# A change to a kernel

A Trainium2 kernel in raw Bass. Each change is traced through the code before it is run; then its result is given, and at the end why.

## The inputs

From the reference program:

~~~python
D_MODEL = 1024
BATCH = 1
SEQ = 1024
DEPTH = 1
DEC_BATCH = 8
DEC_SEQ = 8
PAST_LEN = 4096
PAGE_SIZE = 128
MLA_HEADS = 8
NOPE_DIM = 64
ROPE_DIM = 32
V_DIM = 64
Q_LORA = 384
KV_LORA = 256
MLA_WIDTH = MLA_HEADS * V_DIM
MLA_SCALE = (NOPE_DIM + ROPE_DIM) ** -0.5
ROPE_THETA = 10000.0
Q_BLOCK = 128
CONV_DIM = D_MODEL // 2
CONV_WIDTH = 3
MEM_LEN = 256
X_HEADS = 4
X_HEAD_DIM = 128
X_WIDTH = X_HEADS * X_HEAD_DIM
X_SCALE = X_HEAD_DIM ** -0.5
N_BRANCH = 3
NORM_EPS = 1e-6
DEEPNORM_ALPHA = (2 * DEPTH) ** 0.25
DEEPNORM_BETA = (8 * DEPTH) ** -0.25
NEG_INF = -1e30
SPLIT_SIZES = (Q_LORA, KV_LORA, ROPE_DIM, MLA_WIDTH,
               CONV_DIM, CONV_DIM, CONV_DIM, CONV_DIM,
               X_WIDTH, X_WIDTH, N_BRANCH * D_MODEL)
IN_COLS = int(sum(SPLIT_SIZES))
SPLIT_POINTS = tuple(int(v) for v in np.cumsum(SPLIT_SIZES)[:-1])
kernel_name = "hybrid_mla_shortconv_memxattn_step"
~~~

The reference program's inputs, by name, type and shape:

~~~text
x_prompt: float32 [1, 1024, 1024]
x_sample: float32 [8, 8, 1024]
mem_prompt: float32 [1, 256, 1024]
cache_ckv: float32 [1, 320, 128, 256]
cache_kr: float32 [1, 320, 128, 32]
cache_conv: float32 [1, 8, 2, 512]
cache_mem_k: float32 [1, 8, 256, 4, 128]
cache_mem_v: float32 [1, 8, 256, 4, 128]
page_table: int32 [8, 32]
w_in: float32 [1, 1024, 7328]
q_norm_g: float32 [1, 384]
kv_norm_g: float32 [1, 256]
w_uq: float32 [1, 384, 768]
w_uk: float32 [1, 256, 8, 64]
w_uv: float32 [1, 256, 8, 64]
conv_w: float32 [1, 3, 512]
w_mk: float32 [1, 1024, 512]
w_mv: float32 [1, 1024, 512]
w_p_mla: float32 [1, 512, 1024]
w_p_conv: float32 [1, 512, 1024]
w_p_x: float32 [1, 512, 1024]
w_o: float32 [1, 1024, 1024]
ln_g: float32 [1, 1024]
ln_b: float32 [1, 1024]
~~~

## The kernel

This version passes the check below. Parts that the changes do not touch are left out, as marked.

~~~python
from contextlib import ExitStack
import numpy as np
import concourse.bass as bass
from concourse import mybir
F32 = mybir.dt.float32
F32R = mybir.dt.float32r
I32 = mybir.dt.int32
ALU = mybir.AluOpType
ACT = mybir.ActivationFunctionType
AX = mybir.AxisListType.X
P = 128
BANK = 512
# ... lines 13 to 15 left out
SEQ, DECB, DECS, MEM = 1024, 8, 8, 256
CONV_W = 3
NS = DECB * DECS
T = SEQ + NS
NPT = SEQ // P
NT = NPT + 1
PAST, PAGE = 4096, 128
NPAGES = PAST // PAGE
H, NOPE, ROPE, VD = 8, 64, 32, 64
QK = NOPE + ROPE
HALF = ROPE // 2
QL, KVL = 384, 256
QT, CT = QL // P, KVL // P
MLAW, CONVD, XH, XD = H * VD, D // 2, 4, 128
XW = XH * XD
LAT = QL + KVL + ROPE
# ... lines 32 to 35 left out
NEG = -1e30
# ... lines 37 to 65 left out
def project_latents(nc, ps, a, k, at):
# ... lines 67 to 76 left out
    k["uq"], k["ukv"] = m("p2_uq", [P, QT, H * QK]), m("p2_kv", [P, 2, CT, H * VD])
# ... lines 78 to 86 left out
    assert w_at + 4 * (2 * QT * H * QK + 4 * CT * H * VD) <= w_at + 8 * KT * LAT
    m = Map(nc, w_at)
    k["uqh"], k["uql"] = m("p2_uqh", [P, QT, H * QK], F32R), m("p2_uql", [P, QT, H * QK], F32R)
    k["kvh"], k["kvl"] = m("p2_kvh", [P, 2, CT, H * VD], F32R), m("p2_kvl", [P, 2, CT, H * VD], F32R)
# ... lines 91 to 96 left out
    krt, krs = m("p2_krt", [P, NT, ROPE]), m("p2_krs", [P, NT, ROPE])
    k["kr"] = m("p2_kr", [P, NT, ROPE])
# ... lines 99 to 108 left out
    def t_place(n):
        return (n % (NGR // 2)) // 2, n // (NGR // 2), slice(n % 2 * GW, (n % 2 + 1) * GW)
    w_in = a["w_in"][0]
    with ExitStack() as c:
# ... lines 113 to 118 left out
        blank = f32(wlq[:, KT - 1, 0:BANK])
# ... lines 120 to 130 left out
        def _(sp):
# ... lines 132 to 140 left out
            def t_store(n):
                z, _ = t_set(n)
                kt, pp, cols = t_place(n)
                cols = slice(pp * PW + cols.start, pp * PW + cols.stop)
# ... lines 145 to 147 left out
            def b_store(n):
                blk, part, pp = n // 4, n // 2 % 2, n % 2
                kh, th = ((0, 0), (1, 0), (1, 1))[blk]
                tiles = -((2 * pp + th + 1) * -PW // P)
                sp.wait_ge((xh_done, xl_done)[part], tiles)
                src = (xh, xl)[part][:, kh * KH:(kh + 1) * KH, (2 * pp + th) * PW:(2 * pp + th + 1) * PW]
# ... lines 154 to 202 left out
        def _(pe):
            def turn(i):
# ... lines 205 to 218 left out
            def latents(i, chunks):
                r, b = rows(i), 4 + 2 * (i % 2)
                tok = slice(i * P, i * P + r)
# ... lines 222 to 226 left out
                for t in chunks:
# ... lines 228 to 236 left out
                    for n, (out, x, w) in enumerate(products):
                        on = dict(start=(t == 0 and n == 0), stop=(t == KT - 1 and n == len(products) - 1),
                                  skip_group_check=(i == NT - 1))
# ... lines 240 to 249 left out
            turn(0)
            turn(1)
            latents(0, [0])
            idle_products(1)
            for t in range(KT):
# ... lines 255 to 257 left out
                if t == 3 or t == 5:
                    turn(2 + (t - 3) // 2)
            for i in range(2, NT):
                latents(i, range(KT))
                if i + 2 < NT:
                    turn(i + 2)
# ... lines 264 to 267 left out
            for h in range(XH):
                for n, (t0, tn) in enumerate(PIECES):
# ... lines 270 to 272 left out
                    wc = slice(h * P, (h + 1) * P)
# ... lines 274 to 335 left out
        def _(dve):
# ... lines 337 to 342 left out
            def x_lo(i):
# ... lines 344 to 346 left out
                tok = slice(i * P, i * P + r)
# ... lines 348 to 350 left out
            def make(n):
# ... lines 352 to 356 left out
                elif n < 4:
# ... lines 358 to 424 left out
            for tt, r in ((slice(0, NPT), P), (slice(NPT, NT), NS)):
                dve.tensor_tensor(krt[0:r, tt], raw[0:r, tt], k["cos"][0:r, tt], ALU.mult)
                dve.tensor_tensor(krs[0:r, tt, 0:HALF], raw[0:r, tt, HALF:ROPE], k["sin"][0:r, tt, 0:HALF], ALU.mult)
                dve.tensor_tensor(krs[0:r, tt, HALF:ROPE], raw[0:r, tt, 0:HALF], k["sin"][0:r, tt, HALF:ROPE],
# ... lines 429 to 437 left out
        def _(pool):
            for u in range(NW):
                hi, lo, t = halves(u)
                pool.wait_ge(wh_done, u + 1)
                mine = slice(0, CUT if u < KT else XW)
# ... lines 443 to 449 left out
def key_ends(k, u):
    cols = slice(u // 4 * BANK, (u // 4 + 1) * BANK)
    _, _, kh, kl = k["split"]
    return k["kT"][:, u % 4, cols], kh[0:NOPE, 0, cols], kl[0:NOPE, 0, cols]
def key_bank(u):
    return 7 if u == 7 else 6
def keys_product(pe, ps, k, u):
    tokens = slice(u // 4 * BANK, (u // 4 + 1) * BANK)
    pair = slice(u % 4 * P, (u % 4 + 1) * P)
    for t in range(CT):
        for n, (w, x) in enumerate(((k["kvh"], k["gh"]), (k["kvl"], k["gh"]), (k["kvh"], k["gl"]))):
            last = pe.matmul(ps[:, key_bank(u), :], w[:, 0, t, pair], x[:, t, tokens],
                             start=(t == 0 and n == 0), stop=(t == CT - 1 and n == 2))
    last.then_inc(k["k_done"], 1)
def keep_keys(nc, ps, k, u):
    nc.scalar.wait_ge(k["k_done"], u + 1)
    return nc.scalar.activation(key_ends(k, u)[0], ps[:, key_bank(u), :], ACT.Copy).then_inc(k["k_kept"], 1)
def make_qkv(nc, ps, a, k, at, block):
    uqh, uql, kvh, kvl, kr, tok = k["uqh"], k["uql"], k["kvh"], k["kvl"], k["kr"], k["tok"]
    assert at <= k["qkv_at"] - 4 * (2 * QT * H * QK + 4 * CT * H * VD)
    ch = Map(nc, at)("p2_ch", [P, 2, QT, P], F32R)
    m = Map(nc, k["qkv_low"])
    t1, t2 = m("p2_t1", [P, H, ROPE]), m("p2_t2", [P, H, ROPE])
    cl = m("p2_cl", [P, 2, QT, P], F32R)
    assert m.at <= k["high"]
    gh, gl = k["gh"], Map(nc, k["qkv_at"])("p2_gl", [P, CT, SEQ], F32R)
    k["gl"] = gl
    m = Map(nc, k["qkv_at"] + 2 * 4 * 2 * (QT + CT) * P)
    qh, ql = m("p3_qh", [QK, 2, SEQ], F32R), m("p3_ql", [QK, 2, SEQ], F32R)
    kh, kl = m("p3_kh", [QK, 2, SEQ], F32R), m("p3_kl", [QK, 2, SEQ], F32R)
    k["split"] = qh, ql, kh, kl
    k["split_at"] = k["qkv_at"] + 2 * 4 * 2 * (QT + CT) * P
# ... lines 482 to 484 left out
    with ExitStack() as c:
# ... lines 486 to 489 left out
        q_kept, k_kept, v_kept = sem("q_kept"), sem("k_kept"), sem("v_kept")
        k |= {"k_done": k_done, "k_kept": k_kept, "v_kept": v_kept, "qkv_turned": turned}
# ... lines 492 to 495 left out
        def head_ends(n):
            part = HEAD_PARTS[n]
            cols = slice((part % 2) * BANK, (part % 2 + 1) * BANK)
            bank = (2, 3, 0, 1)[n]
            if part < 2:
                return ps[0:QK, bank, :], [qh[:, 0, cols]], [ql[:, 0, cols]]
            return (ps[0:ROPE, bank, :], [kh[NOPE:QK, s, cols] for s in range(2)],
                    [kl[NOPE:QK, s, cols] for s in range(2)])
# ... lines 504 to 513 left out
        def _(pe):
            def turn(p):
# ... lines 516 to 520 left out
                for t in range(QT + CT):
# ... lines 522 to 524 left out
                if i == NPT:
                    last = pe.transpose(ps[0:ROPE, 2 * s + 1, CT * P:CT * P + r], kr[0:r, i, :], k["ident"][0:r, 0:r])
                last.then_inc(turned, 1)
            def queries(p):
# ... lines 529 to 533 left out
                for half in range(2):
                    cols = slice(half * 4 * QK, (half + 1) * 4 * QK)
                    for t in range(QT):
# ... lines 537 to 542 left out
                        for n, (out, x, w) in enumerate(products):
                            last = pe.matmul(ps[0:out, (4 if p else 6) + half, 0:4 * QK], x, w[:, t, cols],
                                             start=(t == 0 and n == 0), stop=(t == QT - 1 and n == len(products) - 1),
                                             skip_group_check=(p == 0))
                last.then_inc(q_done, 1)
            def values(p):
# ... lines 549 to 552 left out
                tokens = slice((p - 1) * P, p * P)
                for t in range(CT):
                    for n, (x, w) in enumerate(((gh, kvh), (gh, kvl), (gl, kvh))):
                        last = pe.matmul(ps[:, 7, :], x[:, t, tokens], w[:, 1, t, :],
                                         start=(t == 0 and n == 0), stop=(t == CT - 1 and n == 2))
                last.then_inc(v_done, 1)
            def keys(u):
                if u:
                    pe.wait_ge(k_kept, u)
# ... lines 562 to 573 left out
            turn(0)
            for p in range(LAST):
                turn(p + 1)
# ... lines 577 to 591 left out
        def _(act):
            def hi(p):
# ... lines 594 to 599 left out
                c1 = ps[:, 2 * s + 1, 0:CT * P].rearrange("p (t w) -> p t w", w=P)
# ... lines 601 to 603 left out
                else:
                    nc.scalar.activation(k["cnT"][:, :, :], c1[:, :, 0:r], ACT.Copy)
                    last = nc.scalar.activation(k["krT"][:, :], ps[0:ROPE, 2 * s + 1, CT * P:CT * P + r], ACT.Copy)
                last.then_inc(ch_done, 1)
            def keep_q(p):
# ... lines 609 to 611 left out
                if p == 0:
                    for half in range(2):
                        cols = slice(half * 4 * QK, (half + 1) * 4 * QK)
# ... lines 615 to 620 left out
                for half in range(2):
                    cols = slice(half * 4 * QK, (half + 1) * 4 * QK)
# ... lines 623 to 657 left out
        def _(dve):
            def lo(p):
# ... lines 660 to 664 left out
                c1 = ps[:, 2 * s + 1, 0:CT * P].rearrange("p (t w) -> p t w", w=P)
                low = cl[:, s, :, 0:r] if p else ch[:, s, :, NS:2 * NS]
                last = dve.tensor_tensor(low, c0[:, :, 0:r], f32(ch[:, s, :, 0:r]), ALU.subtract)
                if p:
                    tokens = slice((p - 1) * P, p * P)
                    last = dve.tensor_tensor(gl[:, :, tokens], c1, f32(gh[:, :, tokens]), ALU.subtract)
                last.then_inc(cl_done, 1)
            def rope(p):
                i = order[p]
                r = rows(i)
                if p == 0:
                    dve.wait_ge(q_low_kept, 1)
                    for half in range(2):
                        cols = slice(half * 4 * QK, (half + 1) * 4 * QK)
# ... lines 679 to 685 left out
                cos = k["cos"][0:r, i, :].unsqueeze(1).broadcast_to([r, H, ROPE])
                sin = k["sin"][0:r, i, :].unsqueeze(1).broadcast_to([r, H, ROPE])
                dve.tensor_tensor(t1[0:r], qr, cos, ALU.mult)
                dve.tensor_tensor(t2[0:r, :, 0:HALF], qr[:, :, HALF:ROPE], sin[:, :, 0:HALF], ALU.mult)
                dve.tensor_tensor(t2[0:r, :, HALF:ROPE], qr[:, :, 0:HALF], sin[:, :, HALF:ROPE], ALU.mult).then_inc(q_rope, 1)
# ... lines 691 to 715 left out
def prompt_attention(nc, ps, a, k, at, block):
# ... lines 717 to 719 left out
    m = Map(nc, at)
    qh, ql, kh, kl = k["split"]
    PR, PT, LAG = 8, 4, 3
    QB = 2 * P
    pr = m("p3_pr", [P, PR, SEQ])
    pt = m("p3_pt", [P, PT, BANK])
    low = m("p3_low", [VD, 2, QB])
    nmax, tot, rec = m("p3_nmax", [P, PR]), m("p3_tot", [P, PR]), m("p3_rec", [P, PR])
    assert m.at <= k["split_at"]
    blocks = [(h, j) for h in range(H) for j in BLOCKS]
    NB = len(blocks)
    units = [(h, 2 * j + e) for h, j in blocks for e in range(2)]
    NU = len(units)
    n_chunks = lambda n: units[n][1] // 4 + 1
    BANKS = (0, 2, 0, 1, 2, 0, 2, 3)
    bank_of = lambda n: BANKS[n % NPT]
    after = lambda n: n - (2, 2, 2, 3, 3, 2, 2, 3)[n % NPT]
# ... lines 737 to 743 stand in the diff
            return []
        return [[("chunk", g - g % 4 + b, m) for b, m in pair] for pair in PAIRS[g % 4]]
    def chunks(g):
        return [item for pair in pairs(g) for item in pair]
    by_pe = lambda g: [item for item in turns(g) if item[2] < 2]
    ring = []
    for g in range(NB + LAG):
        ring += chunks(g - LAG)[:2] + by_pe(g) + chunks(g - LAG)[2:]
    place = {r: p for p, r in enumerate(ring)}
    chunk_no = {r: c for c, r in enumerate([r for r in ring if r[0] == "chunk"])}
    turn_no = {r: c for c, r in enumerate([r for g in range(NB) for r in turns(g)])}
    block_end = [place[("chunk", g, j)] + 1 for g, (_, j) in enumerate(blocks)]
    def members(item):
        _, g, m = item
        h, j = blocks[g]
        both = [(2 * m, 0), (2 * m, 1), (2 * m + 1, 0), (2 * m + 1, 1)]
        return both if m < j else [both[0], both[1], both[3]]
    with ExitStack() as c:
# ... lines 762 to 768 left out
        k_kept, v_kept = k["k_kept"], k["v_kept"]
        def wait_out(eng, item):
            if item[0] == "turn":
                eng.wait_ge(lo_done, turn_no[item] + 1)
            else:
                eng.wait_ge((pt_act, pt_dve)[chunk_no[item] % 2], chunk_no[item] // 2 + 1)
        def turn_ends(item):
            _, n, part = item
            cols = slice((part % 2) * BANK, (part % 2 + 1) * BANK)
            if part < 2:
                return ps[0:QK, 4 + place[item] % 2, :], qh[:, n % 2, cols], ql[:, n % 2, cols]
            raw = k["kT"][n % 2 * NOPE:(n % 2 + 1) * NOPE, n // 2, cols]
            return raw, kh[0:NOPE, n % 2, cols], kl[0:NOPE, n % 2, cols]
# ... lines 782 to 786 left out
            sp.wait_ge(k["qkv_turned"], NT)
            sp.dma_start(k["mem"][:, :, :], a["mem_prompt"][0].rearrange("(t p) d -> p t d", p=P)).then_inc(mem_in, 16)
            sp.dma_start(k["w_mk"][:, :, :], a["w_mk"][0].rearrange("(t p) n -> p t n", p=P)).then_inc(w_mk_in, 16)
            sp.wait_ge(mem_in, 16)
            sp.wait_ge(w_mk_in, 16)
        @block.tensor
        def _(pe):
            def turn(item):
                _, n, part = item
                p = place[item]
                if p >= 2:
                    wait_out(pe, ring[p - 2])
                for j in range(4):
                    i = (part % 2) * 4 + j
                    src = k["q"][:, i, n * QK:(n + 1) * QK]
                    last = pe.transpose(ps[0:QK, 4 + p % 2, j * P:(j + 1) * P], src, k["ident"][:, :])
                last.then_inc(turned, 1)
            def turn_probs(item):
                _, g, m = item
                p = place[item]
                wait_out(pe, ring[p - 2])
                if m == 0:
                    pe.wait_ge(normed, 2 * g + 2)
                for x, (kt, e) in enumerate(members(item)):
                    last = pe.transpose(ps[:, 4 + p % 2, x * P:(x + 1) * P],
                                        pr[:, (2 * g + e) % PR, kt * P:(kt + 1) * P], k["ident"][:, :])
                last.then_inc(turned, 1)
            def scores(n):
                h, i = units[n]
                s, b = h % 2, bank_of(n)
                if h and n % NPT == 0:
                    pe.wait_ge(lo_done, 4 * h - 1)
                elif h and n % NPT == 2:
                    pe.wait_ge(lo_done, 4 * h)
                if n >= 2:
                    pe.wait_ge(exped, after(n) + 1)
                elif n == 0:
                    pe.wait_ge(k["h_low"], len(HEAD_PARTS))
                    pe.wait_ge(k["first_low"], 2)
                q = slice(i * P, (i + 1) * P)
                for ck in range(i // 4 + 1):
                    k0, kn = ck * BANK, min(BANK, (i + 1) * P - ck * BANK)
                    for j, (x, w) in enumerate(((qh, kh), (qh, kl), (ql, kh))):
                        last = pe.matmul(ps[:, b + ck, 0:kn], x[:, s, q], w[:, s, k0:k0 + kn],
                                         start=(j == 0), stop=(j == 2))
                last.then_inc(scored, 1)
            def values(item):
# ... lines 834 to 837 left out
                if c == 0:
                    pe.wait_ge(k_kept, H)
# ... lines 840 to 842 left out
                on = dict(start=(m == 0), stop=(m == j))
                pe.matmul(ps[0:VD, 6 + g % 2, 0:QB], k["v"][:, 2 * m, h, :], pt[:, c % PT, 0:QB], **on)
                q0 = 0 if m < j else P
                last = pe.matmul(ps[VD:2 * VD, 6 + g % 2, q0:QB], k["v"][:, 2 * m + 1, h, :],
                                 pt[:, c % PT, QB:2 * QB - q0], **on)
                last.then_inc(valued, 1)
            behind = []
            for g in range(NB + LAG):
                if g < NB:
                    scores(2 * g)
                if not pairs(g - LAG):
                    scores(2 * g + 1)
                    for item in by_pe(g):
                        turn(item)
                if g == 0:
                    pe.wait_ge(k_kept, 6)
                    keys_product(pe, ps, k, 6)
# ... lines 860 to 865 stand in the diff
                    if x == 0 and g < NB:
                        scores(2 * g + 1)
                    if x == 0:
                        for item in by_pe(g):
                            turn(item)
                    for item in behind:
                        values(item)
                    behind = pair
            for item in behind:
                values(item)
        @block.scalar
        def _(act):
            def high(item):
                if item[2] < 2:
                    act.wait_ge(turned, place[item] + 1)
                else:
                    act.wait_ge(k_kept, H // 2 + item[1] // 2 + 1)
# ... lines 883 to 908 left out
            for g in range(NB + LAG + 1):
                mine = [item for item in chunks(g - LAG) if chunk_no[item] % 2 == 0]
                if 1 <= g <= NB and g != 2:
# ... lines 912 to 916 left out
                if g < NB:
# ... lines 918 to 927 left out
        def _(dve):
# ... lines 929 to 964 left out
            for g in range(NB + LAG + 1):
                mine = [item for item in chunks(g - LAG) if chunk_no[item] % 2 == 1]
                if 1 <= g <= NB:
                    recip(2 * g - 2)
                if g < NB:
# ... lines 970 to 972 left out
                if 1 <= g <= NB:
                    recip(2 * g - 1)
                if g < NB:
# ... lines 976 to 989 left out
G = NPAGES // 4
NG = DECB * G
S, LAG, AHEAD, NSC, IN_FLIGHT = 4, G, 6, G + 4, 4
# ... lines 993 to 995 left out
def decode_space(nc, k, at):
    e = {}
    m = Map(nc, at)
    e["qlat"], e["qrope"] = m("p5_qlat", [P, CT, DECB, H * DECS]), m("p5_qrope", [P, DECB, H * DECS])
    e["mask"] = m("p5_mask", [H * DECS, DECB, NS])
    e["rows"], e["rot_rows"] = m("p5_rows", [P, NR, 2], I32), m("p5_rot_rows", [P, NR], I32)
    e["row_in"] = m("p5_row_in", [P, 1])
    e["raw_r"] = m("p5_rawr", [P, RAWR, ROTK * ROPE])
    e["raw_r_end"] = m.at
    e["end"] = k["top"] + 4 * QT * H * QK - 4 * ROWK * NAT * KVL
# ... lines 1006 to 1010 left out
    e["q_rows"] = Map(nc, k["q_rows_at"])("p5_q_rows", [P, 2, KVL // 32, H * DECS])
# ... lines 1012 to 1014 left out
    e["kT"], e["rT"] = m("p5_kT", [P, 2 * S, 4, KVL // 32, 32]), m("p5_rT", [P, 2 * S, 4, 32])
    return e
KEYS_EARLY = (7, 11, 15, 19, 23, 27, 32, 32)
def key_slot(n):
    return (n + S) % (2 * S)
def raw_slot(h):
    return (h + NAT - 2) % NAT
def turn_key_group(dve, e, n):
    h, part = n // 2, slice(n % 2 * 4, n % 2 * 4 + 4)
# ... lines 1024 to 1026 left out
def turn_rotary(dve, e, n):
# ... lines 1028 to 1030 left out
    return dve.transpose(e["rT"][:, x:x + 2].rearrange("p x a w -> p (x a w)"),
                         e["raw_r"][:, r % RAWR, half * ROWK * ROPE:(half + 1) * ROWK * ROPE])
# ... lines 1033 to 1050 left out
def cross_prompt(nc, ps, a, k, at, e, clear_old, block):
# ... lines 1052 to 1054 left out
    wuk, qlat, qrope = k["ukv"][:, 0], e["qlat"], e["qrope"]
# ... lines 1056 to 1059 left out
    pr, pt = m("p4_pr", [P, PR, MEM]), m("p4_pt", [P, 2, MT, BANK])
    wukT, qsT = m("p5_wukT", [NOPE, H, KVL]), m("p5_qsT", [NOPE, H, NS])
# ... lines 1062 to 1066 left out
    assert m.at <= TOP - 4 * 2 * CT * H * VD
# ... lines 1068 to 1071 left out
    with ExitStack() as c:
# ... lines 1073 to 1085 left out
        e["prompt_y"], e["prompt_out"], e["prompt_units"] = y_kept, o_done, NU // 4
        @block.sync
        def _(sp):
# ... lines 1089 to 1096 left out
            for t in range(CT):
                for z in range(4):
                    sp.dma_start(k["q_kept"][:, :, 4 * t + z, :].rearrange("b r w -> r b w"),
                                 qlat[32 * z:32 * (z + 1), t, :, :]).then_inc(q_stored, 16)
            sp.wait_ge(q_stored, 16 * 4 * CT)
# ... lines 1102 to 1109 left out
        def _(pe):
# ... lines 1111 to 1129 left out
            for h in range(H):
# ... lines 1131 to 1133 left out
            for t in range(CT):
                for j in range(H // 2):
# ... lines 1136 to 1141 left out
            for t in range(CT):
# ... lines 1143 to 1157 left out
            def scores(n):
                i, h = units[n]
                if n >= 3:
                    pe.wait_ge(exped, n - 2)
                pe.matmul(ps[:, n % 3, 0:MEM], k["qx"][:, h, i * P:(i + 1) * P], kT[:, h, :],
                          start=True, stop=True).then_inc(scored, 1)
# ... lines 1164 to 1183 left out
            for n in range(NU + 6):
                if n < NU:
                    scores(n)
# ... lines 1187 to 1191 left out
        def _(act):
# ... lines 1193 to 1225 left out
            def keep_y(f):
                i, h = units[4 * f]
                act.wait_ge(o_done, f + 1)
                nc.scalar.activation(k["y_x"][:, h, i * P:i * P + BANK], ps[:, 5 + f % 2, :], ACT.Copy).then_inc(y_kept, 1)
# ... lines 1230 to 1237 left out
        def _(dve):
            by_seq = lambda x: x.rearrange("p b (h w) -> p h b w", w=DECS)
            def mem_low(z):
                dve.wait_ge(mh_done, z + 1)
                cols = slice(2 * z, 2 * z + 2)
# ... lines 1243 to 1254 left out
            for j in range(4):
                last = dve.tensor_copy(by_seq(qrope[j * ROPE:(j + 1) * ROPE]),
                                       q[NOPE:QK].rearrange("p h (b w) -> p h b w", w=DECS))
            last.then_inc(q_kept, 1)
            dve.wait_ge(uk_turned, 1)
            for z in range(2):
                for t in range(CT):
# ... lines 1262 to 1275 left out
            for t in range(CT):
                last = dve.tensor_copy(by_seq(qlat[:, t]),
                                       ps[:, LAT_BANK[t], :].rearrange("p (h b w) -> p h b w", b=DECB, w=DECS))
# ... lines 1279 to 1335 left out
def late_space(nc, k, e, at, dec_at):
# ... lines 1337 to 1342 left out
    assert m.at <= at + 4 * (2 * NT * ROPE + CT * NS + NS + KVL) == dec_at
# ... lines 1344 to 1362 left out
def decode_attention(nc, ps, a, k, at, e, late, clear_old, block):
    R = H * DECS
    HK = BANK // 2
    NB = KVL // 32
    raw_c, raw_r, raw_in, raw_r_in = e["raw_c"], e["raw_r"], e["raw_in"], e["raw_r_in"]
    qlat, qrope, mask, wuv = e["qlat"], e["qrope"], e["mask"], k["ukv"][:, 1]
    q_rows, q_in = e["q_rows"], e["q_in"]
    kT, rT = e["kT"], e["rT"]
    m = Map(nc, at + 8 * S * P * (NB + 1))
# ... lines 1372 to 1374 left out
    ptn = m("p5_ptn", [NS, 2, R])
    gmax, nmax, mh = m("p5_gmax", [P, DECB, G + 2]), m("p5_nmax", [P, 2]), m("p5_mh", [P, 2])
    tots, tot, rec = m("p5_tots", [P, 2, G + 1]), m("p5_tot", [P, 2]), m("p5_rec", [P, 2])
    tlow, tsum = m("p5_tlow", [R, 2]), m("p5_tsum", [R, 2])
    on, pair_id = m("p5_on", [P, KVL]), m("p5_pair_id", [P, R])
    oT = m("p5_oT", [P, CT, H, NS])
    SIDE = 4
    def bank_at(n):
        return 4 if n // S == 1 else 0
    def probs_at(p):
        return 5 + p // 2 % 2, pt[:, p // 2 % 2]
    def acc(b):
        return 0 if b == DECB - 1 else 7
    assert m.at <= k["kv_at"]
    with ExitStack() as c:
        sem = lambda n: k["sem"]("p5_" + n)
        keys_done, scored, s_done = e["keys_done"], sem("scored"), sem("s_done")
        side_turned, side_kept, cleared = sem("side_turned"), sem("side_kept"), sem("cleared")
        upper, shifted, low_max, maxed, exped = (sem("upper"), sem("shifted"), sem("low_max"), sem("maxed"),
                                                 sem("exped"))
        tot_done, tot_shift, tot_sum, rec_low, recd = (sem("tot_done"), sem("tot_shift"), sem("tot_sum"),
                                                       sem("rec_low"), sem("recd"))
        p_turned, pt_done, pv_done = sem("p_turned"), sem("pt_done"), sem("pv_done")
        o_normed, o_turned, o_placed = sem("o_normed"), sem("o_turned"), sem("o_placed")
        rest_kept = sem("rest_kept")
# ... lines 1400 to 1406 stand in the diff
            body = flat[:, 0:(DECB - 1) * step].rearrange("p (b w) -> p b w", w=step)
            return body[:, :, 0:DECS], flat[:, (DECB - 1) * step:]
        @block.sync
        def _(sp):
            for b in range(2, DECB):
                sp.wait_ge(scored, (b - 1) * G // S)
                load_queries(sp, k, e, b)
                if b >= DECB - KV_EARLY:
                    x = b - (DECB - KV_EARLY)
                    sp.wait_ge(keys_done, NH - 9 + 3 * x)
                    load_mem(sp, a, late["kv"][:, x], x, k["kv_early"][x])
            mid = list(range(KV_EARLY, KV_EARLY + KV_MID))
            for blk, part in X_EARLY:
                if mid and late["x_free"](blk, part) >= NG - LAG:
                    sp.wait_ge(scored, NG // S)
                    for b in mid:
# ... lines 1423 to 1427 left out
        def _(pe):
            def turn_side(j):
# ... lines 1430 to 1434 left out
                last = pe.transpose(ps[0:NS, SIDE, 0:R], sn[:, j, :], k["ident"][0:R, 0:R])
# ... lines 1436 to 1440 left out
            def turn_out(b):
                pe.wait_ge(o_normed, b + 1)
                for t in range(CT):
                    last = pe.matmul(ps[:, SIDE, (1 + t) * R:(2 + t) * R], on[:, t * P:(t + 1) * P], pair_id[:, :],
                                     start=True, stop=True)
                return last
            def scores(n, part):
                b = n // G
                x = key_slot(n)
                cols = lambda i, f: ps[f * R:(f + 1) * R, bank_at(n) + i, 0:S * 64].rearrange("p (x w a) -> p x a w", x=S, a=2)
                if 0 in part:
                    pe.wait_ge(q_in[b % 2], 64 * (b // 2 + 1))
                    if n == S:
                        pe.wait_ge(rest_kept, 1)
                    else:
                        pe.wait_ge(s_done, S if n == 2 * S else n)
                    pe.wait_ge(keys_done, n // 2 + 2)
                for d in part:
                    for f in range(2):
                        for i in range(4):
                            rows = slice(32 * i, 32 * (i + 1))
                            last = pe.matmul(cols(i, f), q_rows[rows, b % 2, d, :],
                                             kT[rows, x:x + S, 2 * f:2 * f + 2, d, :], start=(d == 0), stop=False,
                                             tile_position=(32 * i, f * R))
                if NB - 1 not in part:
                    return
                for f in range(2):
                    for i in range(4):
                        rows = slice(32 * i, 32 * (i + 1))
                        last = pe.matmul(cols(i, f), qrope[rows, b, :], rT[rows, x:x + S, 2 * f:2 * f + 2, :],
                                         start=False, stop=True, tile_position=(32 * i, f * R))
                last.then_inc(scored, 1)
            def new_scores(part):
                for b in range(DECB):
                    own = slice(b * DECS, (b + 1) * DECS)
                    ql, key = ((qlat[:, part, b, :], k["cnT"][:, part, own]) if part < CT else
                               (qrope[0:ROPE, b, :], k["krT"][:, own]))
                    last = pe.matmul(new[:, own], ql, key, start=(part == 0 and b == 0), stop=(part == CT),
                                     skip_group_check=True)
                if part == CT:
                    last.then_inc(new_scored, 1)
            def turn_probs(p):
                pe.wait_ge(exped, p // G * (G + 1) + 3 + p % G)
                if p >= 4:
                    pe.wait_ge(pt_done, p // 2 - 1)
                for w in range(4):
                    last = pe.transpose(ps[:, probs_at(p)[0], w * P:(w + 1) * P],
                                        sc[:, (p + w // 2) % NSC, w % 2:HK:2],
                                        k["ident"][:, :])
                last.then_inc(p_turned, 1)
            def values(n):
                b, g = n // G, n % G
                pe.wait_ge(pt_done, n // 2 + 1)
                to, held = acc(b), probs_at(n - n % 2)[1]
                if g == 0:
                    pe.wait_ge(side_kept, b + 1)
                    if 0 < b < DECB - 1:
                        pe.wait_ge(o_normed, b)
                for f in range(2):
                    for e in range(2):
                        last = pe.matmul(ps[e * R:(e + 1) * R, to, 0:KVL], held[:, n % 2, f, e * R:(e + 1) * R],
                                         raw_c[:, raw_slot(n // 2), 4 * (n % 2) + 2 * e + f, :], start=(g == 0 and f == 0),
                                         stop=(g == G - 1 and f == 1))
                    if g == 0 and f == 0:
                        for z in range(2):
                            own = slice(z * KVL // 2, (z + 1) * KVL // 2)
                            pe.matmul(ps[z * R:(z + 1) * R, to, own], ptn[:, b % 2, :], k["cn"][:, own], start=False,
                                      stop=False, tile_position=(0, z * R))
                last.then_inc(pv_done, 1)
            def pair(p):
                values(p)
                values(p + 1)
# ... lines 1513 to 1527 stand in the diff
                    turn_probs(0)
                elif p > 0 and p % G == 0:
                    scores(n, range(NB // 2))
                    turn_side(p // G)
                    turn_probs(p)
                    scores(n, range(NB // 2, NB))
                else:
                    scores(n, range(NB))
                if p >= 0:
                    turn_probs(p + 2)
                    pair(p)
                    if p % G == 0:
                        turn_probs(p + 4)
                    pair(p + 2)
            turn_side(DECB - 1)
            turn_probs(NG - G)
            for p in range(NG - G, NG, 2):
                if p + 2 < NG:
# ... lines 1546 to 1553 left out
            for h in range(H):
                for t in range(CT):
                    last = pe.matmul(ps[0:VD, 7, h * NS:(h + 1) * NS], wuv[:, t, h * VD:(h + 1) * VD], oT[:, t, h, :],
                                     start=(t == 0), stop=(t == CT - 1))
            last.then_inc(y_done, 1)
        def out_cols(b):
            src = ps[:, SIDE, R:(1 + CT) * R].rearrange("p (t h w) -> p t h w", h=H, w=DECS)
            return [(oT[:, t, :, b * DECS:(b + 1) * DECS], src[:, t]) for t in range(CT)]
        @block.scalar
        def _(act):
            def side(j):
                act.wait_ge(side_turned, j + 1)
                last = nc.scalar.activation(ptn[:, j % 2, :], ps[0:NS, SIDE, 0:R], ACT.Copy)
# ... lines 1567 to 1577 left out
            def exps(b, g):
# ... lines 1579 to 1581 left out
                r = R if g < 0 else P
# ... lines 1583 to 1591 left out
            act.wait_ge(prompt_out, e["prompt_units"])
            nc.scalar.activation(k["y_x"][:, h, i * P:i * P + BANK], ps[:, bank, :],
                                 ACT.Copy).then_inc(rest_kept, 1)
# ... lines 1595 to 1612 left out
        def _(dve):
            def keys(n):
                if n >= 2 * S:
                    dve.wait_ge(scored, (n - 2 * S) // S + 1)
# ... lines 1617 to 1619 left out
            def keys_at(n):
                if n <= S:
                    return ((2 * S, 2 * S + 2), (3 * S,))[n // S]
                return [x for x in (n + AHEAD, n + AHEAD + 2) if x < NG]
            def new_keys():
                dve.wait_ge(new_scored, 1)
                own = new.rearrange("p (b w) -> p b w", w=DECS)
                body, last = own_keys(sn)
                dve.tensor_tensor(body, own[:, 0:DECB - 1, :], body, ALU.add)
                dve.tensor_tensor(last, own[:, DECB - 1, :], last, ALU.add).then_inc(new_kept, 1)
                dve.wait_ge(new_kept, 1)
                dve.tensor_reduce(gmax[0:R, 0:DECB - 1, G], body, AX, ALU.max)
                dve.tensor_reduce(gmax[0:R, DECB - 1, G:G + 1], last, AX, ALU.max).then_inc(new_maxed, 1)
            def keep_scores(n):
                b, g = n // G, n % G
                dve.wait_ge(scored, n // S + 1)
# ... lines 1636 to 1638 left out
                src = ps[:, bank_at(n):bank_at(n) + 4, n % S * 64:(n % S + 1) * 64]
                dve.tensor_tensor_reduce(by_row(sc[:, n % NSC, :]), src, by_row(zero[:, :]), 1.0, -3e38, ALU.add, ALU.max,
                                         gmax[:, b, g:g + 1]).then_inc(s_done, 1)
                if g == G - 1:
# ... lines 1643 to 1648 left out
                    dve.tensor_reduce(mh[R:P, s:s + 1], gmax[R:P, b, 0:G], AX, ALU.max).then_inc(upper, 1)
# ... lines 1650 to 1652 left out
                    dve.tensor_copy(gmax[0:R, b, G + 1:G + 2], mh[R:P, s:s + 1]).then_inc(shifted, 1)
# ... lines 1654 to 1656 left out
                    elif b >= 2:
                        dve.wait_ge(exped, (b - 1) * (G + 1))
                    dve.tensor_reduce(nmax[0:R, s:s + 1], gmax[0:R, b, :], AX, ALU.max, negate=True).then_inc(low_max, 1)
                    dve.wait_ge(low_max, b + 1)
                    dve.tensor_copy(nmax[R:P, s:s + 1], nmax[0:R, s:s + 1]).then_inc(maxed, 1)
# ... lines 1662 to 1666 left out
            def total(b):
# ... lines 1668 to 1675 left out
                dve.tensor_copy(one(tlow, 0, R), one(tot, R, P)).then_inc(tot_shift, 1)
                dve.wait_ge(tot_shift, b + 1)
                dve.tensor_tensor(one(tsum, 0, R), one(tot, 0, R), one(tlow, 0, R), ALU.add).then_inc(tot_sum, 1)
                dve.wait_ge(tot_sum, b + 1)
                dve.reciprocal(one(rec, 0, R), one(tsum, 0, R)).then_inc(rec_low, 1)
                dve.wait_ge(rec_low, b + 1)
                dve.tensor_copy(one(rec, R, P), one(rec, 0, R)).then_inc(recd, 1)
            def side(j):
                dve.wait_ge(side_turned, j + 1)
                dve.tensor_copy(ptn[:, j % 2, :], ps[0:NS, SIDE, 0:R]).then_inc(side_kept, 1)
# ... lines 1686 to 1694 left out
            dve.wait_ge(prompt_out, e["prompt_units"])
            dve.wait_ge(k["stored"][1], 32)
            dve.memset(zero[:, :], 0.0)
            dve.tensor_copy(pair_id[0:R, :], k["ident"][0:R, 0:R])
            dve.tensor_copy(pair_id[R:P, :], k["ident"][R:P, R:P])
            dve.memset(tots[:, :, :], 0.0).then_inc(cleared, 1)
            dve.wait_ge(cleared, 1)
            for n in range(0, NG, S):
                p = n - LAG
                if p >= 0 and p % G == S:
                    total(p // G)
                early_keys = keys_at(n)[:1] if n > S else []
                for x in early_keys:
                    keys(x)
                for x in range(n, n + S):
# ... lines 1710 to 1727 left out
            for h in range(XH):
                dve.tensor_copy(q6[:, :, h, 0:DECS], k["qx_s"][:, h, :].rearrange("p (b s) -> p b s", s=DECS))
        @block.gpsimd
        def _(pool):
# ... lines 1732 to 1735 left out
            for n in range(0, NG, S):
                pool.wait_ge(scored, n // S + 1)
                fetch(n // 2 + 5)
                if n // S + RAWR + 1 < NR:
                    gather_rotary(nc, a, e, n // S + RAWR + 1)
# ... lines 1741 to 1759 left out
def merge_space(nc, k, at, late):
# ... lines 1761 to 1776 left out
    e["pd"] = [m(f"p7_pd{z}", [P, DECB, 2 + DECS]) for z in range(2)]
# ... lines 1778 to 1821 left out
def w_sum(dve, e, g, i):
# ... lines 1823 to 1830 left out
    elif i == S2:
# ... lines 1832 to 1835 left out
    elif i == S3:
# ... lines 1837 to 1853 left out
def cross_decode(nc, ps, a, k, at, e, block):
# ... lines 1855 to 1860 left out
    R = P // XH
# ... lines 1862 to 1875 left out
    with ExitStack() as c:
# ... lines 1877 to 1905 left out
        def _(pe):
            def turn(b):
# ... lines 1908 to 1916 left out
            def scores(b):
                pe.wait_ge(kt_low, b + 1)
                pe.wait_ge(kt_high, b + 1)
                if b:
                    pe.wait_ge(exped, b)
                for h in range(XH):
                    last = pe.matmul(ps[h * R:(h + 1) * R, 4, 0:MEM], q[:, b, h, :], kT[:, b % 2, h, :], start=True,
                                     stop=True, tile_position=(0, h * R))
                last.then_inc(scored, 1)
# ... lines 1926 to 1932 left out
            def values(b):
# ... lines 1934 to 1936 left out
                for j in range(MT):
                    for h in range(XH):
                        last = pe.matmul(ps[h * R:(h + 1) * R, 6, 0:XD], pt[:, b % 2, j, h * R:(h + 1) * R],
                                         kv(b)[:, 1, j, h * XD:(h + 1) * XD], start=(j == 0), stop=(j == MT - 1),
                                         tile_position=(0, h * R))
# ... lines 1942 to 1956 left out
            for r in range(DECB + 3):
                in_step(((r, turn), (r - 1, scores), (r - 2, turn_probs), (r - 3, values), (r - 4, turn_out)))
# ... lines 1959 to 1994 left out
        def _(dve):
# ... lines 1996 to 2019 left out
            def keep_y(b):
                dve.wait_ge(o_turned, b + 1)
                src = ps[:, 7, 0:P].rearrange("p (h w) -> p h w", w=R)
                dve.tensor_copy(k["y_x"][:, :, SEQ + b * DECS:SEQ + (b + 1) * DECS], src[:, :, 0:DECS]).then_inc(y_kept, 1)
# ... lines 2024 to 2038 left out
def merge(nc, ps, a, k, e, block):
# ... lines 2040 to 2054 left out
    ring = slabs("p7_ring", ring_at, [P, T])
# ... lines 2056 to 2067 left out
    g_two, b_two = t("p8_g_two", [P, BANK]), t("p8_b_two", [P, BANK])
# ... lines 2069 to 2071 left out
    two = [(slice(half * NS, (half + 1) * NS), slice(half * BANK, (half + 1) * BANK)) for half in range(2)]
# ... lines 2073 to 2083 left out
    STARTS = (A11, S1, A12)
    def banks(g, chain):
        lo = (2 * (g % 2), 4, 6)[chain]
        return slice(lo, lo + 2)
# ... lines 2088 to 2099 left out
    with ExitStack() as c:
# ... lines 2101 to 2125 left out
        def wait_slot(eng, g, o, second=0):
# ... lines 2127 to 2130 left out
            elif s < RST:
# ... lines 2132 to 2149 left out
        def _(sp):
# ... lines 2151 to 2162 left out
            def load_gate(p):
# ... lines 2164 to 2168 left out
                if bi < 2:
# ... lines 2170 to 2173 left out
                    sp.dma_start(ring[p % 4][:, :], k["g_kept"][BRANCHES[bi], d]).then_inc(ring_in[p % 4], 16)
# ... lines 2175 to 2228 left out
            for part, half in two:
                sp.dma_start(g_two[part, :], a["ln_g"][:, half].broadcast_to([NS, BANK])).then_inc(ln_in, 16)
                sp.dma_start(b_two[part, :], a["ln_b"][:, half].broadcast_to([NS, BANK])).then_inc(ln_in, 16)
            def r_dma(i):
                if i >= 2:
                    sp.wait_ge(h_done, i - 1)
                if i == NT - 1:
                    for part, half in two:
                        sp.dma_start(xr[part, i % 2, 0:BANK], x_src(i, "x_prompt", "x_sample")[:, half]
# ... lines 2238 to 2256 left out
            for part, half in two:
                sp.dma_start(x_src(NT - 1, "y_p", "y_s")[:, half], hb[part, (NT - 1) % 2, 0:BANK]
# ... lines 2259 to 2263 left out
        def _(pe):
            def product(g, i):
                q = NPROD * g + i
                if g == 0:
                    if i == A11:
                        pe.wait_ge(cross_conv, 1)
                    elif i == A12:
# ... lines 2271 to 2277 left out
                elif i == S1 and g:
                    pe.wait_ge(added[2], g)
                elif i == S2:
                    pe.wait_ge(kept[0], g + 1)
                elif i == A12 and g:
                    pe.wait_ge(added[0], g)
                elif i == S3:
                    pe.wait_ge(kept[2], g + 1)
                elif i == S4:
                    pe.wait_ge(kept[1], g + 1)
                elif i == A22:
# ... lines 2289 to 2293 left out
                for z in range(2):
                    for t in range(KH):
                        for n, (part, v) in enumerate(((0, xh), (0, xl), (1, xh))):
                            last = pe.matmul(ps[:, lo + z, 0:PW], w[:, q % NW, part, t, :], v[:, t, z * PW:(z + 1) * PW],
                                             start=(i in STARTS and t == 0 and n == 0), stop=(t == KH - 1 and n == 2),
                                             skip_group_check=(i not in STARTS))
# ... lines 2300 to 2305 left out
            for p in range(NJ):
# ... lines 2307 to 2310 left out
                for n, (t0, tn) in enumerate(PIECES):
# ... lines 2312 to 2315 left out
                    elif g == 4:
                        pe.wait_ge(added[2], NGRP)
                    elif g == 6:
                        pe.wait_ge(added[1], NGRP)
                        pe.wait_ge(c21_kept, NGRP)
                    elif g >= 8:
# ... lines 2322 to 2331 left out
            for i in range(NT):
# ... lines 2333 to 2335 left out
                elif i == 1:
# ... lines 2337 to 2351 left out
                for t in range(KT):
# ... lines 2353 to 2357 left out
                    mine = slice(i * P, i * P + r)
                    for q, (v, o) in enumerate(((mh[:, t, mine], oh), (mh[:, t, mine], ol), (ml[t][:, mine], oh))):
                        for half in range(2):
                            last = pe.matmul(ps[0:r, 2 * (i % 2) + half, :], v, o[t][:, half * BANK:(half + 1) * BANK],
# ... lines 2362 to 2364 left out
        def _(act):
# ... lines 2366 to 2385 left out
            def u_high(bi, j):
                if bi == 0:
                    act.wait_ge(prod_done, NQ1 - NPROD + S1 + 1)
                elif bi == 1:
# ... lines 2390 to 2404 left out
            for g in range(NGRP):
                for i in range(NPROD):
# ... lines 2407 to 2410 left out
                    elif i > 3:
# ... lines 2412 to 2445 left out
        def _(dve):
# ... lines 2447 to 2454 left out
            def finish(g, o):
# ... lines 2456 to 2475 left out
                elif kind == "b":
# ... lines 2477 to 2479 left out
                else:
# ... lines 2481 to 2485 left out
                    else:
# ... lines 2487 to 2489 left out
                        by_seq = lambda ap: ap.rearrange("p (b s) -> p b s", s=DECS)
                        last = dve.tensor_tensor(pd[tile][:, :, 2:2 + DECS], by_seq(v[:, 1, pn:PW]), by_seq(y[:, SEQ:T]),
                                                 ALU.mult)
                    last.then_inc(used, 1)
            def convolve(g, tile):
# ... lines 2495 to 2500 left out
                y_d = y[:, SEQ:T].rearrange("p (b s) -> p b s", s=DECS)
                for n in range(CONV_W):
                    tap = cw[:, n, j:j + 1]
                    for src, dst in ((x_p[:, n:n + SEQ], y[:, 0:SEQ]), (x_d[:, :, n:n + DECS], y_d)):
# ... lines 2505 to 2512 left out
                dve.tensor_copy(st[:, j, 2:2 + 2 * DECB].rearrange("p (b k) -> p b k", k=2), x_d[:, :, DECS:DECS + 2]
# ... lines 2514 to 2579 left out
            for p in range(NJ):
                bi, d = divmod(p, KT)
                for n, (t0, tn) in enumerate(PIECES):
# ... lines 2583 to 2588 left out
                    else:
                        dve.wait_ge(ring_in[p % 4], 16 * (p // 4 + 1))
                        gate = ring[p % 4][:, t0:t0 + tn]
# ... lines 2592 to 2626 left out
            for i in range(NT):
# ... lines 2628 to 2630 left out
                width, g_w, b_w = (BANK, g_two, b_two) if last_tile else (D, g_b, b_b)
# ... lines 2632 to 2636 left out
                src = ps[0:r, 2 * s:2 * s + width // BANK, :].rearrange("p b w -> p (b w)")
# ... lines 2638 to 2640 left out
                for half in range(width // BANK):
                    last = dve.bn_stats(stats[0:r, s, half, :], h[:, half * BANK:(half + 1) * BANK])
# ... lines 2643 to 2659 left out
def hybrid_step(nc, a):
    with ExitStack() as c:
        ps = c.enter_context(nc.psum_tensor("ps", [P, 8, BANK], F32))
# ... lines 2663 to 2678 left out
        k["q_kept"] = nc.dram_tensor("q_kept", [DECB, 32, KVL // 32, H * DECS], F32).ap()
        small = keep.at
        k |= {"ssq": keep("ssq", [P, NT, 2]), "q_s": keep("q_s", [NS, H * QK]), "qx_s": keep("qx_s", [P, XH, NS])}
# ... lines 2682 to 2684 left out
        k["y_x"], k["y_mla"] = keep("y_x", [P, XH, T]), keep("y_mla", [P, H // 2, T])
# ... lines 2686 to 2688 left out
        k["top"] = TOP - 4 * (QT * H * QK + 2 * CT * H * VD)
        attn = Map(nc, keep.at)
        k["cos"], k["sin"] = attn("cos", [P, NT, ROPE]), attn("sin", [P, NT, ROPE])
        k["cnT"], k["krT"], k["cn"] = attn("cnT", [P, CT, NS]), attn("krT", [ROPE, NS]), attn("cn", [NS, KVL])
# ... lines 2693 to 2698 left out
        k["q"] = attn("q", [P, NPT, H * QK])
        k["kT"] = attn("kT", [P, H // 2, SEQ])
        k["gh"] = attn("gh", [P, CT, SEQ], F32R)
        k["v"] = attn("v", [P, NPT, H, VD])
# ... lines 2703 to 2710 left out
        before = len(sems)
# ... lines 2712 to 2721 left out
def tables():
    pos = np.zeros((NT, P), np.float32)
    pos[:NPT] = np.arange(SEQ, dtype=np.float32).reshape(NPT, P)
    pos[NPT, :NS] = np.tile(PAST + np.arange(DECS, dtype=np.float32), DECB)
    freq = np.float32(10000.0) ** (-np.arange(HALF, dtype=np.float32) * np.float32(2.0 / ROPE))
# ... lines 2727 to 2732 left out
    new = np.full((H, DECS, DECB, DECB, DECS), NEG)
    for b in range(DECB):
        for s in range(DECS):
            new[:, s, b, b, :s + 1] = 0.0
    new = new.reshape(H * DECS, DECB, NS)
    row_in = (np.arange(P) % RPP)[:, None]
    return {"ident": np.eye(P), "cos": cos, "sin": sin, "causal": causal, "new_mask": new,
# ... lines 2740 to 2743 left out
_OUTS = [("y_p", (1, SEQ, D)), ("y_s", (DECB, DECS, D)), ("new_ckv_p", (1, 1, SEQ, KVL)),
         ("new_kr_p", (1, 1, SEQ, ROPE)), ("new_conv_p", (1, 1, 2, CONVD)), ("new_mem_k", (1, 1, MEM, XH, XD)),
         ("new_mem_v", (1, 1, MEM, XH, XD)), ("new_ckv_s", (1, DECB, DECS, KVL)),
         ("new_kr_s", (1, DECB, DECS, ROPE)), ("new_conv_s", (1, DECB, 2, CONVD))]
# ... lines 2748 to 2761 left out
~~~

## The check

Each version is built for the chip and then run in the instruction-level simulator with its race detector on. The run must end, and the outputs must be finite and agree with the reference within bounds. A version can fail by a data race, a semaphore race, a deadlock, NaN or inf, wrong values, a read of memory that it has not written, or a refusal by the build. The simulator fills memory that was never written with NaN and refuses most reads of bytes that still belong to an earlier tile. The race detector takes semaphore waits and drains, with what follows from them, as order. Queue order serves between TensorE's matmuls and transposes, except in the row-tile case below; on another engine it does not order a compute instruction's write after an earlier compute instruction's read, whatever the distance. It also counts as data races, when nothing orders them, two engines on one PSUM bank and 32-partition quadrant, reads included; two matmuls from different row tiles of one tiling mode into one bank and quadrant; and two Pool instructions in which different Q7 cores both read or both write the same 16 partitions, the cores being counted from each operand's start partition. A wait on an engine's compute instruction covers its earlier compute instructions. Most reads of SBUF or PSUM bytes last written under another tensor's name are refused, padding included.

## Change 1, to the kernel above

~~~diff
--- before.py
+++ after.py
@@ -737,7 +737,8 @@
     assert all(n_chunks(n) == 1 for n in range(NU) if n % NPT in (2, 3, 6, 7))
     def turns(g):
         h = g // 4 + 1
-        return [("turn", h, part) for part in ((1,), (2, 3), (0,), ())[g % 4]] if g < NB and h < H else []
+        parts = ((1,), (2, 3), (0,), ()) if g >= 4 else ((), (), (1, 2), (3, 0))
+        return [("turn", h, part) for part in parts[g % 4]] if g < NB and h < H else []
     PAIRS = [[((0, 0), (0, 1)), ((0, 2), (0, 3))], [((1, 0), (2, 0))], [((2, 1), (2, 2))], [((3, 0), (3, 1))]]
     def pairs(g):
         if not 0 <= g < NB:
@@ -860,6 +861,10 @@
                 elif g == 1:
                     pe.wait_ge(v_kept, NPT)
                     keys_product(pe, ps, k, 7)
+                elif g == 2:
+                    pe.wait_ge(k_kept, 7)
+                    for _ in range(4):
+                        pe.matmul(ps[:, 6, :], kl[:, 0, 0:P], kh[:, 0, 0:BANK], start=True, stop=True)
                 for x, pair in enumerate(pairs(g - LAG)):
                     for item in pair:
                         turn_probs(item)
@@ -1400,7 +1405,7 @@
         y_done, q6_clear = sem("y_done"), sem("q6_clear")
         prompt_y, prompt_out = e["prompt_y"], e["prompt_out"]
         new_scored, new_kept, new_maxed = sem("new_scored"), sem("new_kept"), sem("new_maxed")
-        new = ps[0:R, bank_at(S), S * 64:S * 64 + NS]
+        new = ps[0:R, 3, S * 64:S * 64 + NS]
         def own_keys(x):
             step = NS + DECS
             flat = x.rearrange("p b w -> p (b w)")
@@ -1513,15 +1518,13 @@
             for n in range(0, NG, S):
                 p = n - LAG
                 if n == S:
-                    new_scores(CT)
-                if n == 0:
+                    pe.wait_ge(prompt_y, e["prompt_units"] - 1)
                     scores(n, range(3))
-                    pe.wait_ge(prompt_y, e["prompt_units"] - 1)
-                    pe.wait_ge(rest_kept, 1)
                     new_scores(0)
                     scores(n, range(3, 6))
                     new_scores(1)
                     scores(n, range(6, NB))
+                    new_scores(CT)
                 elif p == 0:
                     scores(n, range(NB))
                     turn_side(0)
~~~

### Trace

1. Hunks in order.
 - `turns(g)`: the four head-1 turns move from g=0..2 to g=2 (parts 1, 2) and g=3 (parts 3, 0). This feeds `by_pe`, `ring`, `place`, `turn_no` and banks `4 + p % 2`.
 - g==2 on PE: a wait `k_kept >= 7`, then four matmuls into bank 6 from `kl` and `kh`.
 - `new`: bank 4 becomes bank 3, columns 256:320 (`S*64` = 256, NS = 64).
 - Decode PE loop: `new_scores` moves from n=0 and n=S to n=S only. The `prompt_y` wait moves with it, and the `rest_kept` wait at n=0 goes.

2. `turn_no`. Before, the head-1 order was 1, 2, 3, 0; after, g=2 gives 1, 2 and g=3 gives 3, 0. The numbers are unchanged, so `wait_out` for turns keeps its `lo_done` targets. For g >= 4 the tuple is the old one. First use of head 1 is `scores(8)` at g=4, which waits `lo_done >= 3`; all four turns are listed before that.

3. `ring` before the change, with `ring += chunks(g - LAG)[:2] + by_pe(g) + chunks(g - LAG)[2:]` and LAG=3.
 - g=0 gives turn(1,1) at place 0; g=1 gives nothing; g=2 gives turn(1,0) at place 1.
 - g=3 gives chunk(0,0) at 2 and chunk(0,1) at 3.
 - The first chunk therefore waited on `ring[0]`.

4. `ring` after the change.
 - g=0 and g=1 give nothing, since `turns` is empty and `pairs(-3)`, `pairs(-2)` return `[]`.
 - g=2: parts (1, 2), of which `item[2] < 2` keeps only part 1, at place 0.
 - g=3: chunk(0,0) at place 1, chunk(0,1) at 2, turn(1,0) at 3, chunk(0,2) at 4, chunk(0,3) at 5.

5. Does every user of `ring[p - 2]` guard small p? `turn` has `if p >= 2:`. `turn_probs` has the bare line `wait_out(pe, ring[p - 2])`. For chunk(0,0), p=1, so the index is -1, which Python resolves to the last entry of the list.

6. What is that entry? NB = 8 heads x 4 blocks = 32. The last trip, g=34, adds `chunks(31)`, with `PAIRS[3]` = ((3,0),(3,1)), so `ring[-1]` is ("chunk", 31, 1). Chunks per head are 4+2+2+2 = 10, so 80 in all, and this one has `chunk_no` 79. `wait_out` takes its else branch: `(pt_act, pt_dve)[1]`, value 79//2+1 = 40. PE therefore waits for `pt_dve >= 40` before transposing any probability chunk.

7. Can `pt_dve` reach 40 otherwise? It stands for odd chunks copied out of banks 4/5 into `pt`; its increments are in left-out DVE lines. Those copies need transposes which only PE's `turn_probs` issues, and chunk(0,0) is the first of them. PE issues in program order, so nothing behind the wait runs. Both odd and even chunks, all 80, lie behind it. The wait cannot be met.

8. Does PE get that far? At g=2 the order is `scores(4)`, `scores(5)`, turn(1,1) at p=0 without a wait, then `k_kept >= 7`. Key product 6 was issued at g=0, and its keep brings the count to 7. The four matmuls write bank 6 after that keep has read it. Their operands are F32R SBUF slices of 96 partitions that `scores(0)` already read after `h_low` and `first_low`; slot 0 is first rewritten for head 2. The later `values` of block 0 opens bank 6 with start on the same engine, whose matmuls complete in order. This hunk closes.

9. Decode, n=0 now takes the plain `scores(n, range(NB))`. At n=4, `scores` waits `rest_kept`, so the removed wait is still held for banks 4-7.

10. Bank 3 for `new`: `keep_scores(0..3)` on DVE reads `ps[:, bank_at(n):bank_at(n) + 4, ...]`, banks 0-3. PE at n=4 waits `rest_kept`, `keys_done >= 4` and `prompt_y`, none of which is `s_done`. `new_scores(0)` can then write bank 3, quadrants 0-1, while DVE reads it; the Trainium skill's PSUM page makes that a collision even at disjoint columns. No printed line orders the two. This is a possible bank race, but it sits in decode.

11. Ranking. Prompt attention precedes decode, and the `ring[-1]` wait in step 6 blocks PE at g=3 on every schedule. The bank 3 race would come only after it. The forecast is that PE stops at `pt_dve >= 40` and the run never ends.

Verdict before the run: it deadlocks (chance of passing: 2 in 100).

### Result

The version deadlocked.

~~~text
DeadlockException: Deadlock detected!
simulate(): machine quiescent with 33 timeline(s) still parked — deadlock:
  core 0 I-2221: parked on SemWait { wait: SyncWait { sync_type: semaphore, id: 176, ant_name: Some("p3_pt_dve"), wait_mode: sem_ge_imm, wait_value: Some(40), wait_reg: None }, receive_overhead_ns: 12 }
  core 0 I-3306: parked on SemWait { wait: SyncWait { sync_type: semaphore, id: 172, ant_name: Some("p3_turned"), wait_mode: sem_ge_imm, wait_value: Some(2), wait_reg: None }, receive_overhead_ns: 8 }
  core 0 I-3866: parked on SemWait { wait: SyncWait { sync_type: semaphore, id: 172, ant_name: Some("p3_turned"), wait_mode: sem_ge_imm, wait_value: Some(3), wait_reg: None }, receive_overhead_ns: 7 }
[cut]
~~~

## Trying a fix

Steps 5 and 6 found it: I-2221 is PE's `p3_pt_dve` wait for 40; the later `p3_turned` waits for 2 and 3 follow from it. `turn_probs` needs the guard `turn` has. Step 10's bank 3 hazard also needs waits, before `new_scores(0)` and before `scores(8)`. The message is cut.

~~~diff
--- before.py
+++ after.py
@@ -806,5 +806,6 @@
                 _, g, m = item
                 p = place[item]
-                wait_out(pe, ring[p - 2])
+                if p >= 2:
+                    wait_out(pe, ring[p - 2])
                 if m == 0:
                     pe.wait_ge(normed, 2 * g + 2)
@@ -1521,4 +1522,5 @@
                     pe.wait_ge(prompt_y, e["prompt_units"] - 1)
                     scores(n, range(3))
+                    pe.wait_ge(s_done, S)
                     new_scores(0)
                     scores(n, range(3, 6))
@@ -1527,4 +1529,5 @@
                     new_scores(CT)
                 elif p == 0:
+                    pe.wait_ge(new_kept, 1)
                     scores(n, range(NB))
                     turn_side(0)
~~~

Place 1 is the first use of bank 5 in the ring, so it needs no wait. `s_done >= 4` puts the DVE reads and row tile 96's writes before `new`; `new_kept` puts its read before `scores(8)`. The main risk is chunk(0,3), place 5, which waits `lo_done >= 4`: if left-out DVE lines serve that chunk before the g=3 turns, another deadlock shows. The ring order makes the better case likely. Chance of passing: 72 in 100.

The patched version passed the check.

The run passed, so the guard lets PE past the first chunk, and the order of left-out DVE lines that the forecast feared at chunk(0,3) does no harm. The guard cures the deadlock. The two bank 3 waits were not tested alone, so their need is not proven. They give up overlap of `new_scores(0)` with the DVE reads, and of `scores(8)` with `new_keys`. The patched version was not run on a chip.

## Why change 1 failed

The code fixes the rule: a wait on the entry two places back needs two earlier entries. Before the change two PE turns stood ahead of the first chunk and supplied them. A chip would hang as well, since the semaphore wait is in the program; the Trainium skill's page on debugging hangs names unsatisfiable semaphore waits as a cause (not run on a chip).

The trace in hindsight. Steps 4 to 6 decided it, and they hold. Step 7 rested on left-out DVE lines for the increments of `pt_dve`; the parked wait bears it out. Step 8 leaned on the left-out keeps for `k_kept`; PE passed that wait, since it reached the chunk wait at g=3, so that doubt is settled. Step 10's possible race, `new` in bank 3 while DVE may still read banks 0-3, was not reached in the failing run. The patched version keeps bank 3 and adds waits there, so no run shows what happens without them.

To carry over. When a change shifts entries of a ring built at trace time, recompute the first places and check every `ring[p - 2]` for a negative index, which Python silently turns into an entry at the end and so into a wait on work that lies behind it.
